# A change to a kernel

A Trainium2 kernel in raw Bass. Each change is traced through the code before it is run; then its result is given, and at the end why.

## The inputs

From the reference program:

~~~python
D_MODEL = 2048
BATCH = 1
SEQ = 256
DEPTH = 1
MIX_WIDTH = D_MODEL
GLA_HEADS = 4
GLA_DV = MIX_WIDTH // 2 // GLA_HEADS
GLA_DK = GLA_DV // 2
GLA_GATE_RANK = 16
GLA_GATE_TAU = 16.0
GLA_CHUNK = 64
DIL_HEADS = 8
DIL_DH = (MIX_WIDTH - GLA_HEADS * GLA_DV) // DIL_HEADS
DIL_PATTERNS = ((128, 1), (512, 4), (2048, 16))
DIL_BLOCK = 128
REL_BUCKETS = 32
REL_MAX_DIST = 2048
FFN_HIDDEN = -(-8 * D_MODEL // (3 * 256)) * 256
RMS_EPS = 1e-6
NEG_INF = -1e30
SPLIT_SIZES = (
    GLA_HEADS * GLA_DK,
    GLA_HEADS * GLA_DK,
    GLA_HEADS * GLA_DV,
    GLA_HEADS * GLA_DV,
    GLA_GATE_RANK,
    DIL_HEADS * DIL_DH,
    DIL_HEADS * DIL_DH,
    DIL_HEADS * DIL_DH,
)
N_IN = sum(SPLIT_SIZES)
DEPTH_2 = 2
RET_HEADS = 4
RET_HEAD_DIM = D_MODEL // 2 // RET_HEADS
RET_WIDTH = RET_HEADS * RET_HEAD_DIM
CONV_WIDTH = D_MODEL - RET_WIDTH
CONV_K = 3
RET_CHUNK = 128
EVEN_IN = 4 * RET_WIDTH + 4 * CONV_WIDTH
ATTN_HEAD_DIM = 64
ATTN_KV_HEADS = ATTN_Q_HEADS // 8
def setup_inputs(seed=0):
    out = dict(first_inputs(seed))
    for name, value in second_inputs(seed + 1).items():
        if name != "x":
            out[name + "_2"] = value
    return out
def setup_inputs(seed=0):
    import zlib
    import numpy as np
    out = dict(_drawn_inputs(seed))
    spreads = {}
    factors = {'gla_onorm_g': 5.053,
     'q_norm_g': 8.0,
     'k_norm_g': 8.0,
     'norm2_g': 3.307,
     'ev_norm_w_2': 3.147,
     'od_norm_w_2': 8.0,
     'od_q_norm_w_2': 8.0,
     'od_k_norm_w_2': 8.0,
     'od_sinks_2': 118.665}
    for name, (base, spread) in spreads.items():
        noise = np.random.default_rng([zlib.crc32(name.encode()), seed]).standard_normal(out[name].shape)
        drawn = base * np.exp(spread * noise) if base else spread * noise
        out[name] = __import__('jax').numpy.asarray(drawn.astype(out[name].dtype))
    for name, factor in factors.items():
        out[name] = (out[name] * factor).astype(out[name].dtype)
    return out
~~~

## The kernel

This version passes the check below. Parts that the changes do not touch are left out, as marked.

~~~python
from contextlib import ExitStack
import numpy as np
import concourse.bass as bass
from concourse import mybir
S, D = 256, 2048
KT = D // 128
NR, NS, LEAD = 4, 3, 2
SINGLE = 8
UW = 1024
COLS = {}
# ... lines 11 to 17 stand in the diff
    return at
NSMALL = columns()
XPARTS = ((0, 1), (1, 2), (2, 4), (4, 6), (6, 8), (8, 12), (12, 16))
XPIECES = ((0, 1), (1, 2)) + tuple((kt, kt + 2) for kt in range(2, KT, 2))
NORMS = ("n1", "n2", "nev", "nod")
# ... lines 23 to 75 left out
    for kind, j in (("oq", 0), ("oq", 1), ("og", 0), ("oq", 2), ("og", 1), ("oq", 3), ("og", 2), ("og", 3)):
# ... lines 77 to 100 left out
EMPTIED_BY_DVE = ("vb", "va", "add", "up", "cu")
WORK = {"cut": (1.06, 1.22, 0), "xsplit": (.9, .9, 0), "sq": (1.65, 0, 0), "norm": (0, 2.4, 0),
# ... lines 103 to 105 left out
        "gret": (1.27, 0, 0), "cc": (1.27, 0, 0), "cb": (1.27, 0, 0), "cg": (1.27, 1.2, 0), "up": (0, 1.5, 0),
        "hturn": (0, 1.78, 0), "hmix": (.63, .69, 0), "add": (0, 1.3, 0), "xturn": (.95, .96, .45),
        "mix": (.6, .69, .45), "cmix": (.63, .69, 0), "cg_mul": (0, .69, 0), "conv": (0, 1.35, 0),
        "cu": (0, 1.45, 0), "aqk": (0, 1.35, .4), "aexp": (1.3, 0, 0), "apt": (.49, 0, .33), "apv": (0, 0, .62),
        "aw": (0, .4, 0), "afin": (0, 1.45, 0), "turn": (0, .75, 0),
        "xsent": (.95, .9, 0), "msent": (.85, .8, 0), "g_gate": (0, .7, .4), "g_min": (0, .7, 0), "g_e": (1.06, 1.1, 0),
        "g_ln": (1.06, 0, 0), "g_g": (0, 1.2, 0), "g_scan": (0, 1.2, 0), "g_l": (0, 1.9, 0), "g_ek": (.63, 0, 0),
        "g_eb": (1.06, 0, 0), "g_en": (1.06, 0, 0), "g_ei": (.63, 0, 0), "g_kd": (0, .7, 0), "g_kq": (0, 3.1, 0),
        "g_kturn": (.6, 0, .45), "g_at": (0, .7, .9), "g_state": (0, .7, .9), "g_o": (1.2, 0, 1.3),
# ... lines 115 to 121 stand in the diff
class Plan:
    def __init__(self, blocks, units):
        self.order, self.said, self.there, self.norms, self.emptied = [], set(), {}, 0, set()
        self.lanes = {"first": [], "att": [], "fin": [], "post": []}
        self.pause = dict.fromkeys(self.lanes, 0)
        self.now, self.through, self.end = 0.0, {"act": 0.0, "dve": 0.0}, {}
        self.turns, self.own, self.place, self.before = [], 0, {}, {}
# ... lines 129 to 131 left out
    def say(self, *p):
        assert p not in self.said, p
        self.said.add(p)
        self.order.append(p)
        act, dve, pe = WORK.get(p[0], (0, 0, 0))
        if p[:2] == ("move", "qk"):
            act, dve = 2.06, 0
        self.now += pe
        if p[0] in ("cut", "cg", "hmix", "xturn", "mix", "cmix", "xsplit", "xsent", "msent"):
            self.work("act", act)
            self.through["dve"] = max(self.through["dve"], self.through["act"])
            self.work("dve", dve)
        else:
            self.work("act", act)
            self.work("dve", dve)
        self.end[p] = max(self.through[x] for x, n in (("act", act), ("dve", dve)) if n) if act + dve else self.now
        if p[0] in ("xturn", "mix", "hmix", "cmix", "xsent", "msent"):
            for i in range(2):
                self.there[(p[1], p[2] + i)] = p
        if p[0] == "xsplit":
            for kt in range(p[2], p[3]):
                self.there[(p[1], kt)] = p
        if p[0] == "norm":
            self.norms += 1
        if p[0] in ("oq_turn", "oapt", "oqk"):
            self.ring += [p] * (3 if p[0] == "oqk" else 1)
        if p[0] in EMPTIED_BY_ACT + EMPTIED_BY_DVE:
            self.emptied.add(p[-1])
# ... lines 160 to 167 left out
    def made(self, *p):
        for _ in range(6):
            if self.end[p] <= self.now:
                break
            yield 1
# ... lines 173 to 203 left out
        say, units = self.say, self.units
# ... lines 205 to 236 left out
        for lo, hi in XPIECES:
# ... lines 238 to 250 left out
        say, kind, a = self.say, b.done[0], b.done[1:]
# ... lines 252 to 293 left out
        elif kind in ("va", "sr", "gate", "rv", "cc", "cb"):
# ... lines 295 to 372 left out
        self.before[p] = there[-ring] if len(there) >= ring else None
# ... lines 374 to 377 left out
        while self.before[p] and self.before[p] not in self.said:
# ... lines 379 to 417 left out
    def dilated(self):
        self.say("bias_load", 0)
        self.say("bias_load", 1)
        yield 2
        yield from self.dilated_heads()
# ... lines 423 to 429 stand in the diff
    def od_quad(self, g):
        say = self.say
        yield from self.free(3)
        yield from self.room("dve", 1.0)
        say("oqk", g)
        yield 1
        yield from self.made("oqk", g)
        yield from self.room("dve", 1.0)
        say("omax", g)
        yield 1
        yield from self.made("omax", g)
        for i in range(4):
            yield from self.room("act", .6)
            say("oexp", g, i)
            yield 2
            if i % 2:
                yield from self.made("oexp", g, i)
                yield from self.free(1)
# ... lines 448 to 456 stand in the diff
    def od_gate(self, g):
        while not any(p[:2] == ("og", g // 2) for p in self.said):
            yield 1
        yield from self.room("dve", 1.0)
        self.say("ogate", g)
        yield 1
        yield from self.turned_and_sent("msent", "M5", 2 * g, "o", g)
# ... lines 464 to 487 left out
        say = self.say
# ... lines 489 to 526 left out
        say = self.say
# ... lines 528 to 540 left out
class Once:
    def __init__(self, e):
        self.e, self.seen = e, {}
    def wait_ge(self, sem, value):
        if self.seen.get(sem.num, 0) < value:
            self.e.wait_ge(sem, value)
            self.seen[sem.num] = value
class Steps:
    def __init__(self, sem):
        self.sem, self.n = sem, 0
    def mark(self, ins):
        self.n += 1
        ins.then_inc(self.sem, 1)
        return self.sem, self.n
def program(nc, t, out):
    f32, f32r, i32 = mybir.dt.float32, mybir.dt.float32r, mybir.dt.int32
# ... lines 557 to 563 left out
    place, count = {}, {}
    for p in plan.order:
        place[p] = count.get(p[0], 0)
        count[p[0]] = place[p] + 1
    def nth(*p):
# ... lines 569 to 576 stand in the diff
            turn[p], n_act = len(turn), n_act + 1
            emptied[p] = ("act", n_act)
        elif p[0] in by_dve:
            turn[p], n_dve = len(turn), n_dve + 1
            emptied[p] = ("dve", n_dve)
        elif p[0] == "oqk":
# ... lines 583 to 591 left out
        elif p[0] in EMPTIED_BY_DVE:
# ... lines 593 to 596 left out
    opened = {p: n + 1 for n, p in enumerate(opens)}
# ... lines 598 to 604 left out
        elif p[0] in ("afin", "oqk"):
# ... lines 606 to 620 left out
    with ctx:
        def sb(name, shape, dt=f32):
            return ctx.enter_context(nc.sbuf_tensor(name, shape, dt))
        def sem(name):
            return ctx.enter_context(nc.semaphore(name))
# ... lines 626 to 634 left out
        A1 = sb("A1", [128, 6144])
# ... lines 636 to 639 left out
        PB = sb("PB", [128, 4, 384])
        st = sb("st", [128, 512])
        bias = sb("bias", [128, 1024])
# ... lines 643 to 649 left out
        s_raw = [sem(f"s_raw{i}") for i in range(NR + SINGLE // 2)]
        s_xt, s_x = [sem(f"s_xt{i}") for i in range(len(XPARTS))], [sem(f"s_x{i}") for i in range(4)]
        s_first, s_warm, s_warmed = sem("s_first"), sem("s_warm"), sem("s_warmed")
        s_n1, s_small, s_rel, s_w2, s_dec = sem("s_n1"), sem("s_small"), sem("s_rel"), sem("s_w2"), sem("s_dec")
        s_bw, s_br, s_out = sem("s_bw"), [sem("s_br0"), sem("s_br1")], sem("s_out")
        s_tail, s_added = sem("s_tail"), sem("s_added")
        s_hi, s_lo, s_mul = sem("s_hi"), sem("s_lo"), sem("s_mul")
        s_bank, s_bank_act, s_bank_dve = sem("s_bank"), sem("s_bank_act"), sem("s_bank_dve")
        s_read_act, s_read_dve = sem("s_read_act"), sem("s_read_dve")
        s_pv, s_ob_act, s_ob_dve = sem("s_pv"), sem("s_ob_act"), sem("s_ob_dve")
        s_split = sem("s_split")
        s_turn, s_sent = sem("s_turn"), sem("s_sent")
        s_send, s_fetch = [sem("s_send0"), sem("s_send1")], [sem(f"s_fetch{i}") for i in range(4)]
        s_sq, s_nsum = sem("s_sq"), sem("s_nsum")
        s_root = sem("s_root")
        s_act_step, s_dve_step, s_pool_step = sem("s_act_step"), sem("s_dve_step"), sem("s_pool_step")
        s_qk_sq, s_qk_sum, s_qk_norm = sem("s_qk_sq"), sem("s_qk_sum"), sem("s_qk_norm")
        s_max, s_exp, s_gated = sem("s_max"), sem("s_exp"), sem("s_gated")
        s_g_e, s_g_ln, s_g_one, s_g_scan, s_g_l = (sem(f"s_g_{n}") for n in ("e", "ln", "one", "scan", "l"))
        s_g_ek, s_g_eb, s_g_en, s_g_ei, s_g_kd, s_g_kq = (sem(f"s_g_{n}") for n in ("ek", "eb", "en", "ei", "kd", "kq"))
        s_g_sq, s_g_sum, s_g_n = sem("s_g_sq"), sem("s_g_sum"), sem("s_g_n")
        s_rope, s_r_sq, s_r_sum, s_r_n = sem("s_rope"), sem("s_r_sq"), sem("s_r_sum"), sem("s_r_n")
        s_on_norm, s_orope = sem("s_on_norm"), sem("s_orope")
        s_conv, s_cg, s_cmix = sem("s_conv"), sem("s_cg"), sem("s_cmix")
# ... lines 674 to 680 stand in the diff
        def C(name, a=0, b=None):
            lo, hi = COLS[name]
            return small[:, lo + a:hi if b is None else lo + b]
        ident, one = C("ident"), C("one")
        def bank(*p):
            return MB[turn[p] % 3]
        def full(*p):
            return s_bank, turn[p] + 1
# ... lines 689 to 693 left out
        def moved(*p):
            by, n = emptied[p]
            return emptied_by[by], n
# ... lines 697 to 734 left out
        mx = st[:, 80:144].rearrange("p (h t) -> p h t", t=2)
# ... lines 736 to 741 left out
        nsink = st[:, 352:384]
# ... lines 743 to 776 left out
        dec_t = bias[:, :].rearrange("p (h t) -> p h t", h=4)
        cgT = PB[:, :, 0:256]
        rO = AW[:, 0:512].rearrange("p (g d) -> p g d", d=256)
        qo = A1[:, 0:2048].rearrange("p (r h t) -> p r h t", r=2, h=4)
        ko = A1[:, 2048:3072].rearrange("p (h t) -> p h t", h=4)
        vo = A1[:, 3072:3584].rearrange("p (t n) -> p t n", t=2)
        kdup = A1[:, 3584:4608].rearrange("p (t h c d) -> p t h c d", t=2, h=4, c=2)
        so = A2[:, 0:2048].rearrange("p (r t n) -> p r t n", r=2, t=2)
        tab = {"k": A2[:, 2048:2304].rearrange("p (a k e n) -> p a k e n", a=2, k=2, e=2),
# ... lines 786 to 796 stand in the diff
            groups = 4 if x == "k" else 8
            def halves(z):
                return z[:, 0:64 * groups].rearrange("p (g e n) -> p g e n", g=groups, e=2)
            tables = [tab["k" if x == "k" else "q"][:, i, k].unsqueeze(1).to_broadcast([128, groups, 2, 32])
# ... lines 801 to 923 left out
        def tensor(e):
# ... lines 925 to 930 left out
            for p in plan.order:
# ... lines 932 to 937 left out
                elif kind == "mul":
# ... lines 939 to 941 left out
                    hi, lo = acts_of(b.acts)
# ... lines 943 to 1012 left out
                elif kind == "oq_turn":
                    on.wait_ge(s_orope, nth("on_rope", *a))
# ... lines 1015 to 1018 left out
                elif kind == "bias":
                    on.wait_ge(s_rel, 48)
                    on.wait_ge(*bank_free(*p))
                    e.matmul(bank(*p)[0:8, 0:384], rel, oh, start=True, stop=True).then_inc(s_bank, 1)
# ... lines 1023 to 1040 left out
                elif kind == "oqk":
                    g, j = a[0], a[0] // 2
                    on.wait_ge(*moved("oq_turn", j, 1))
                    on.wait_ge(*moved("ok_turn", 1))
                    for i in range(3):
                        on.wait_ge(*bank_free("oqk", g, i))
                    on.wait_ge(ob_by[ob_free[p][0]], ob_free[p][1])
                    for i in (0, 2):
                        heads = [(od_bank(g, n), qo[rows_of(n), j % 2, 2 * (g % 2) + n // 2, :],
# ... lines 1050 to 1052 left out
                        for n, (o, q, k) in enumerate(heads):
                            e.matmul(o[:, 128:384], q[:, 128:256], k[:, 0:256], start=True,
                                     stop=True).then_inc(s_pv if i + n == 3 else s_bank, 1)
                elif kind == "oapt":
                    g, i = a
# ... lines 1058 to 1070 stand in the diff
                        for n in (i, i + 1):
                            e.matmul(OB[rows_of(n), 128 * i:128 * i + 256], v[:, 0, :], od_turned(n)[0],
                                     start=True, stop=False, skip_group_check=True)
                        for n in (i, i + 1):
                            last = e.matmul(OB[rows_of(n), 128 * i + 128:128 * i + 256], v[:, 1, :], od_turned(n)[1],
                                            start=False, stop=True, skip_group_check=True)
                    last.then_inc(s_pv, 1)
                elif kind == "apt":
                    on.wait_ge(s_exp, nth("aexp", *a))
                    on.wait_ge(s_small, 32)
                    on.wait_ge(*bank_free(*p))
                    L, o = prob(*a), bank(*p)
# ... lines 1083 to 1085 left out
                elif kind == "apv":
                    h = a[1]
                    on.wait_ge(*moved("apt", *a))
# ... lines 1089 to 1092 left out
                    T = turned("apt", *a)
# ... lines 1094 to 1097 left out
                    e.matmul(o1, T[:, 256:384], v[:, 1, :], start=False, stop=True).then_inc(s_pv, 1)
                elif kind == "g_gate":
                    on.wait_ge(*moved(*find("gates")))
# ... lines 1101 to 1120 left out
                elif kind == "g_state":
                    on.wait_ge(*moved("g_kturn"))
# ... lines 1123 to 1129 left out
                elif kind == "g_o":
                    k, h2 = gparts[a[0]]
                    src = (Z if k == 0 else K)[:, 0:512]
                    on.wait_ge(*moved("g_at", k))
                    on.wait_ge(ob_by[ob_free[p][0]], ob_free[p][1])
                    if k == 1:
                        on.wait_ge(*moved("g_state", h2))
# ... lines 1137 to 1143 left out
                    last.then_inc(s_pv, 1)
# ... lines 1145 to 1156 left out
                elif kind == "r_pv":
                    h = a[0]
                    on.wait_ge(*moved("r_s", h))
# ... lines 1160 to 1164 left out
                    e.matmul(OB[:, 256:512], T[:, 256:384], v[:, 1, :], start=False, stop=True).then_inc(s_pv, 1)
# ... lines 1166 to 1171 left out
        def scalar(e):
            on = Once(e)
            steps = Steps(s_act_step)
# ... lines 1175 to 1179 left out
            def copy(o, i, scale=1.0):
                return e.activation(o, i, AF.Copy, scale=scale)
# ... lines 1182 to 1185 left out
            for p in plan.order:
# ... lines 1187 to 1197 left out
                elif kind in ("xturn", "mix"):
                    hi, kt = acts_of(a[0])[0], a[1]
                    gain = gain_of(p)
                    v = bank(*p)[:, :].rearrange("p (k t) -> p k t", k=2)
                    on.wait_ge(*full(*p))
# ... lines 1203 to 1210 left out
                elif kind in ("xsent", "msent"):
                    hi, kt, gain = acts_of(a[0])[0], a[1], gain_of(p)
                    on.wait_ge(*split_free(a[0]))
                    on.wait_ge(s_small, 32)
                    if a[0] == "M5":
                        on.wait_ge(s_oprod, a[3] + 1)
                        copy(hi[:, kt:kt + 2, :], od_product(a[3]).rearrange("p (c t) -> p c t", c=2)).then_inc(s_split, 1)
# ... lines 1218 to 1222 left out
                elif kind == "xsplit":
                    on.wait_ge(s_n1, 16)
                    on.wait_ge(s_xt[[lo <= a[1] < hi for lo, hi in XPARTS].index(True)], 16)
# ... lines 1226 to 1228 left out
                elif kind == "hmix":
# ... lines 1230 to 1232 left out
                    copy(mh[:, kt:kt + 2, :], hT[:, 2 * h:2 * h + 2, :]).then_inc(s_split, 1)
                elif kind == "cmix":
                    kt, h = a[1], a[3]
                    on.wait_ge(s_cg_mul, nth("cg_mul", a[2], h))
                    on.wait_ge(*split_free("M4"))
                    copy(mh[:, kt:kt + 2, :], yc[:, 2 * h:2 * h + 2, :]).then_inc(s_split, 1)
# ... lines 1239 to 1289 left out
                elif kind == "gates":
                    on.wait_ge(*product(a[-1]))
                    copy(gaT[:, :], banks(a[-1])[0][0:32, 0:256]).then_inc(s_read_act, 1)
                elif kind == "sr":
                    on.wait_ge(*product(a[-1]))
                    on.wait_ge(s_sent, sents[last_sent("msent", "M0", 14)])
# ... lines 1296 to 1302 left out
                elif kind == "aexp":
                    which, h = a
                    L = prob(which, h)
                    on.wait_ge(s_max, nth("aqk", *a))
                    for kb, (lo, hi) in enumerate(((0, 128), (128, 384))):
                        last = e.activation(L[:, lo:hi], L[:, lo:hi], AF.Exp, bias=mx[:, h, kb:kb + 1],
                                            accum_out=sm[:, h, kb:kb + 1])
                    last.then_inc(s_exp, 1)
                elif kind == "oexp":
# ... lines 1312 to 1319 stand in the diff
                    last.then_inc(s_oexp, 1)
                elif kind == "oapt":
# ... lines 1322 to 1328 stand in the diff
                               sents[last_sent("msent", "M4", 6)])
                    copy(od_product(a[0]), OB[:, :]).then_inc(s_ob_act, 1)
                elif kind == "apt":
                    on.wait_ge(*full(*p))
                    on.wait_ge(*turned_free(*p))
                    copy(turned(*p), bank(*p)[:, 0:384]).then_inc(s_bank_act, 1)
                elif kind == "g_e":
                    on.wait_ge(s_g_e, 1)
                    s_n = steps.mark(act(E, E, AF.Exp))
                elif kind == "g_ln":
                    on.wait_ge(*s_n)
                    act(E, E, AF.Ln, bias=one).then_inc(s_g_ln, 1)
                elif kind == "g_ek":
                    on.wait_ge(s_g_l, 1)
                    act(kdT, kdT, AF.Exp, scale=1.0 / 16).then_inc(s_g_ek, 1)
                elif kind == "g_eb":
                    on.wait_ge(s_g_l, 2)
                    act(E, M, AF.Exp, scale=1.0 / 16).then_inc(s_g_eb, 1)
                elif kind == "g_en":
                    act(K, M, AF.Exp, scale=-1.0 / 16).then_inc(s_g_en, 1)
                elif kind == "g_ei":
                    act(qi, by_block(Z)[:, :, 1, :], AF.Exp, scale=1.0 / 16).then_inc(s_g_ei, 1)
                elif kind == "g_kturn":
                    on.wait_ge(*full(*p))
                    on.wait_ge(s_pv, opened[("apv", "d", 7)])
                    copy(kd, bank(*p)[:, :].rearrange("p (h d) -> p h d", h=4)).then_inc(s_bank_act, 1)
                elif kind == "g_o":
                    n = a[0]
                    on.wait_ge(s_pv, opened[p])
                    on.wait_ge(*aw_free("g_o", 0))
                    copy(gT[n], OB[:, :]).then_inc(s_ob_act, 1)
                    on.wait_ge(s_ob_act, ob_n[p])
                    on.wait_ge(*moved("g_at", 1))
# ... lines 1362 to 1373 left out
                elif kind == "gret":
                    on.wait_ge(*product(a[-1]))
                    on.wait_ge(s_sent, sents[last_sent("xsent", "X2")])
                    evacuate(sgr[:, :, 512 * a[0]:512 * a[0] + 512], a[-1], AF.Silu)
                elif kind == "r_pv":
                    h = a[0]
                    on.wait_ge(s_pv, opened[p])
                    on.wait_ge(*aw_free(*p))
                    on.wait_ge(s_g_n, 4)
                    copy(AW[:, 0:512], OB[:, :]).then_inc(s_ob_act, 1)
# ... lines 1384 to 1387 left out
                elif kind in ("cc", "cb"):
# ... lines 1389 to 1392 left out
                    elif j:
                        on.wait_ge(*left("cg", 0, j - 1))
# ... lines 1395 to 1403 left out
                elif kind in ("ok_evac", "oq_evac"):
# ... lines 1405 to 1409 left out
                    else:
                        on.wait_ge(s_dup, 2)
                        if a[0]:
                            on.wait_ge(*full("oq_turn", a[0] - 1, 1))
                    evacuate(T3, b)
                elif kind == "on_sq":
# ... lines 1416 to 1419 left out
                    else:
                        width = 512
                        on.wait_ge(*taken(find("oq_evac", a[0])[-1]))
                        on.wait_ge(s_orope, nth("on_rope", a[0] - 1 if a[0] else "k", 1))
                    on.wait_ge(*flip_free(p))
                    act(w3(W1)[:, :, 0:width], T3[:, :, 0:width], AF.Square).then_inc(s_on_sq, 1)
                elif kind == "ok_turn":
                    k = a[0]
                    on.wait_ge(*full(*p))
                    copy(ko[:, :, 128 * k:128 * k + 128],
                         bank(*p)[:, :].rearrange("p (h t) -> p h t", h=4)).then_inc(s_bank_act, 1)
                elif kind == "oq_turn":
                    j, k = a
                    on.wait_ge(*full(*p))
                    on.wait_ge(s_sent, sents[last_sent("xsent", "X3")])
                    if j >= 2:
                        on.wait_ge(s_pv, opened[("oqk", 2 * (j - 2) + 1)])
                    copy(qo[:, j % 2, :, 128 * k:128 * k + 128],
                         bank(*p)[:, :].rearrange("p (h t) -> p h t", h=4)).then_inc(s_bank_act, 1)
# ... lines 1439 to 1447 left out
        def vector(e):
            on = Once(e)
            steps = Steps(s_dve_step)
            conv_done = (s_conv, 0)
            def tt(o, a, b, op):
                return e.tensor_tensor(o, a, b, op)
            def stt(o, a, s, b, op0, op1):
                return e.scalar_tensor_tensor(out=o, in0=a, scalar=s, in1=b, op0=op0, op1=op1)
            def ts1(o, i, s, op):
                return e.tensor_scalar(o, i, s, None, op)
            def reduce(o, i, op, negate=False):
                return e.tensor_reduce(o, i, AX, op, negate=negate)
# ... lines 1460 to 1474 left out
            for p in plan.order:
# ... lines 1476 to 1574 left out
                elif kind == "hturn":
                    i, b = a
                    on.wait_ge(*taken(find("up", i)[-1]))
                    if i:
                        on.wait_ge(s_split, splits[("hmix",) + hmixes[i - 1]])
# ... lines 1580 to 1597 left out
                elif kind == "norm":
# ... lines 1599 to 1601 left out
                    reduce(nsum, ss, ALU.add).then_inc(s_nsum, 1)
# ... lines 1603 to 1612 left out
                elif kind == "add":
                    b = a[0]
                    j = blocks[b].done[1]
                    if b == len(blocks) - 1:
                        on.wait_ge(s_tail, 1)
                        c = x[:, 0, 512 * j:512 * j + 512]
                        tt(c, banks(b)[0][:, :], c, ALU.add).then_inc(s_added, 1)
# ... lines 1620 to 1633 left out
                elif kind == "qk_sum":
# ... lines 1635 to 1638 left out
                    reduce(rs[:, 0:8], AW[:, :].rearrange("p (g d) -> p g d", d=128), ALU.add).then_inc(s_qk_sum, 1)
                elif kind == "qk_root":
                    root(rs[:, 0:8], rs[:, 0:8], 8, 128, (s_qk_sum, nth(*p)))
                elif kind == "qk_norm":
                    v = W0.rearrange("p (g d) -> p g d", d=128)
                    on.wait_ge(s_root, roots[("qk_root",) + a])
                    tt(v, v, rs[:, 0:8].unsqueeze(2).to_broadcast([128, 8, 128]), ALU.mult).then_inc(s_qk_norm, 1)
# ... lines 1646 to 1662 left out
                elif kind == "gates":
                    on.wait_ge(*full(*p))
                    on.wait_ge(*taken(a[-1]))
                    tt(gaT[:, :], gaT[:, :], bank(*p)[0:32, 0:256], ALU.mult).then_inc(s_bank_dve, 1)
                elif kind == "bias":
                    on.wait_ge(*full(*p))
                    tt(rows, bank(*p)[0:8, 0:384], lnn, ALU.add).then_inc(s_bank_dve, 1)
                elif kind == "aqk":
                    which, h = a
                    L, n = prob(which, h), nth(*p)
                    on.wait_ge(*full(*p))
                    if n > 4:
                        before = [q for q in plan.order if q[0] == "aqk"][n - 5]
                        on.wait_ge(*full("apt", *before[1:]))
                    on.wait_ge(s_br[h % 2], 32 * (h // 2) + 32)
                    stt(L, bank(*p)[:, 0:384], 128 ** -0.5, bias[:, 384 * (h % 2):384 * (h % 2) + 384][:, ::-1],
                        ALU.mult, ALU.add).then_inc(s_bank_dve, 1)
                    on.wait_ge(*moved(*p))
                    reduce(mx[:, h:h + 1, 0:1], L[:, 0:128].unsqueeze(1), ALU.max, True)
                    reduce(mx[:, h:h + 1, 1:2], L[:, 128:384].unsqueeze(1), ALU.max, True).then_inc(s_max, 1)
# ... lines 1683 to 1712 stand in the diff
                    on.wait_ge(s_exp, nth("aexp", which, 2 * g + 1))
                    weight = steps.mark(e.reciprocal(ri[:, hs, :], sm[:, hs, :]))
                elif kind == "ogate":
                    g, j = a[0], a[0] // 2
                    hs = slice(4 * g, 4 * g + 4)
                    on.wait_ge(s_oexp, nth("oexp", g, 3))
                    on.wait_ge(*steps.mark(tt(sm[:, hs, :], sm[:, hs, :], es[:, hs, :], ALU.add)))
                    on.wait_ge(*steps.mark(e.reciprocal(ri[:, hs, :], sm[:, hs, :])))
# ... lines 1721 to 1723 left out
                    tt(AW[:, 512:1024].rearrange("p (t h d) -> p t h d", t=2, h=4),
# ... lines 1725 to 1727 left out
                elif kind == "afin":
                    which, g = a
                    hs = slice(2 * g, 2 * g + 2)
                    on.wait_ge(s_pv, opened[("apv", which, 2 * g + 1)])
                    on.wait_ge(*weight)
                    on.wait_ge(*aw_free(*p))
                    tt(AW[:, 0:512].rearrange("p (g d) -> p g d", d=128), OB[:, :].rearrange("p (g d) -> p g d", d=128),
                       ri[:, hs, :].rearrange("p h t -> p (h t)").unsqueeze(2).to_broadcast([128, 4, 128]),
                       ALU.mult).then_inc(s_ob_dve, 1)
                elif kind == "g_gate":
                    on.wait_ge(*full(*p))
                    on.wait_ge(s_pv, opened[("apv", "d", 7)])
# ... lines 1740 to 1744 left out
                    last.then_inc(s_bank_dve, 1)
                elif kind == "g_min":
                    on.wait_ge(*moved("g_gate", 1))
                    s_n = steps.mark(ts1(M, Z, 0.0, ALU.min))
                elif kind == "g_e":
                    on.wait_ge(*s_n)
                    stt(E, M, 2.0, Z, ALU.mult, ALU.subtract).then_inc(s_g_e, 1)
# ... lines 1752 to 1754 left out
                elif kind == "g_scan":
                    on.wait_ge(s_g_one, 1)
                    on.wait_ge(*s_n)
                    e.tensor_tensor_scan(Z, K, M, 0.0, ALU.mult, ALU.add).then_inc(s_g_scan, 1)
                elif kind == "g_l":
                    Zc = Z.rearrange("p (c t) -> p c t", t=128)
                    causal = steps.mark(e.tensor_copy(C("tril").bitcast(i32), C("tril")))
                    on.wait_ge(s_g_scan, 1)
                    on.wait_ge(s_pv, opened[("apv", "d", 7)])
                    Z0 = by_block(Z)[:, :, 0, :]
                    tt(kdT, Z0[:, :, 127:128].to_broadcast([128, 4, 128]), Z0, ALU.subtract).then_inc(s_g_l, 1)
                    tt(M.rearrange("p (c t) -> p c t", t=128), Zc, Zc[:, :, 63:64].to_broadcast([128, 8, 128]),
                       ALU.subtract).then_inc(s_g_l, 1)
                elif kind == "g_kd":
# ... lines 1769 to 1771 left out
                    tt(kdT, by_block(A2[:, 1024:2048])[:, :, 0, :], kdT, ALU.mult).then_inc(s_g_kd, 1)
                elif kind == "g_kq":
# ... lines 1774 to 1782 left out
                    stt(A2[:, 0:1024], A2[:, 0:1024], 128 ** -0.5, E, ALU.mult, ALU.mult).then_inc(s_g_kq, 1)
                elif kind == "g_at":
                    on.wait_ge(*full(*p))
# ... lines 1786 to 1789 left out
                    tt(dst.bitcast(i32).rearrange("p (h t) -> p h t", h=4),
                       bank(*p)[:, :].bitcast(i32).rearrange("p (h t) -> p h t", h=4),
                       C("tril").bitcast(i32).unsqueeze(1).to_broadcast([128, 4, 128]), ALU.bitwise_and
                       ).then_inc(s_bank_dve, 1)
                elif kind == "g_state":
                    on.wait_ge(*full(*p))
                    e.tensor_copy(state[:, 512 * a[0]:512 * a[0] + 512], bank(*p)[:, :]).then_inc(s_bank_dve, 1)
                elif kind == "g_sum":
                    m = a[0]
                    on.wait_ge(s_g_sq, m + 1)
                    reduce(rg[m], (Z if m % 2 == 0 else K)[:, 512:1024].rearrange("p (g d) -> p g d", d=256),
                           ALU.add).then_inc(s_g_sum, 1)
                elif kind == "g_root":
                    root(st[:, 420:428], st[:, 420:428], 8, 256, (s_g_sum, 4))
                elif kind == "g_n":
# ... lines 1805 to 1808 left out
                    on.wait_ge(s_pv, opened[("g_o", min(m + 2, 3))])
                    on.wait_ge(*moved("g_state", h2))
# ... lines 1811 to 1815 left out
                elif kind == "on_rope":
                    on.wait_ge(s_tables, 1 if a[0] == "k" else 2)
                    k = a[1]
                    on.wait_ge(s_on_norm, nth(*p))
                    if nth(*p) > 1:
                        on.wait_ge(s_orope, nth(*p) - 1)
                    v, crossed, (cos, sin) = rope_of(a[0], k)
                    on.wait_ge(*steps.mark(tt(crossed, v[:, :, ::-1, :], sin, ALU.mult)))
                    on.wait_ge(*steps.mark(tt(v, v, cos, ALU.mult)))
# ... lines 1825 to 1847 left out
                elif kind == "r_s":
                    h = a[0]
                    T = turned(*p)
# ... lines 1851 to 1882 left out
                elif kind == "conv":
# ... lines 1884 to 1889 left out
                    def cw(tap):
# ... lines 1891 to 1902 left out
                    for sem_n in in_place("cg", 0, j):
# ... lines 1904 to 1941 left out
        def gpsimd(e):
            on = Once(e)
            steps = Steps(s_pool_step)
            for p in plan.order:
                kind, a = p[0], p[1:]
                if kind == "bias":
                    on.wait_ge(*moved(*p))
                    e.dma_start(t["rows"], rows).then_inc(s_bw, 16)
                elif kind == "bias_load":
                    h = a[0]
                    on.wait_ge(s_bw, 16)
                    if h >= 2:
                        on.wait_ge(*moved("aqk", "d", h - 2))
# ... lines 1955 to 1958 left out
                elif kind == "g_g":
                    on.wait_ge(s_pv, opened[("apv", "d", 7)])
                    on.wait_ge(*steps.mark(e.memset(K, 1.0)))
# ... lines 1962 to 2051 left out
        blk.vector(vector)
        blk.tensor(tensor)
def constants():
    f = np.float32
    i = np.arange(128)
# ... lines 2057 to 2065 stand in the diff
        return [g(a).astype(f).reshape(2, 128, d // 2).transpose(1, 0, 2).reshape(128, -1) for g in (np.cos, np.sin)]
    c["evcos"], c["evsin"] = angles(256)
    cos, sin = (z.reshape(128, 2, 1, 32) for z in angles(64))
    c["odcos"] = np.concatenate([cos, cos], 2).reshape(128, 128)
    c["odsin"] = np.concatenate([-sin, sin], 2).reshape(128, 128)
    c["one"] = np.ones((128, 1), f)
    log_g = np.log(f(1.0) - f(2.0) ** (f(-5.0) - np.arange(4, dtype=f))).astype(f).astype(np.float64)
    d0 = np.where(k >= j, k - j, 0)
    dec = np.stack([np.concatenate([np.where(k >= j, np.exp(g * d0), 0.0), np.exp(g * (128 + k - j))], 1)
                    for g in log_g], 1)
    dist = np.arange(384) - 128
    safe = np.maximum(dist, 1)
    large = 16 + (np.log(safe / 16) / np.log(2048 / 16) * 16).astype(np.int64)
# ... lines 2079 to 2084 left out
def kernel(x, norm1_g, w_in, gla_gate_w2, gla_gate_b, gla_onorm_g, q_norm_g, k_norm_g, rel_bias, w_out, norm2_g,
# ... lines 2086 to 2094 left out
    def quarters(a):
        return np.tile(np.asarray(a).reshape(4, 32).T, (4, 1))
    c, dec, oh, lnn = constants()
    c.update(n1=col(norm1_g, 16), n2=col(norm2_g, 16), nev=col(ev_norm_w_2, 16), nod=col(od_norm_w_2, 16),
             on=col(gla_onorm_g, 2), qg=quarters(q_norm_g), kg=quarters(k_norm_g), gb=col(gla_gate_b, 4),
             cw=np.asarray(ev_conv_w_2)[0].reshape(3, 8, 128).transpose(2, 1, 0).reshape(128, 24),
             sink=row(od_sinks_2), qn2=row(od_q_norm_w_2), kn2=row(od_k_norm_w_2))
# ... lines 2102 to 2122 left out
~~~

## The check

Each version is built for the chip and then run in the instruction-level simulator with its race detector on. The run must end, and the outputs must be finite and agree with the reference within bounds. A version can fail by a data race, a semaphore race, a deadlock, NaN or inf, wrong values, a read of memory that it has not written, or a refusal by the build. The simulator fills memory that was never written with NaN and refuses most reads of bytes that still belong to an earlier tile.

## Change 1, to the kernel above

~~~diff
--- before.py
+++ after.py
@@ -11,7 +11,7 @@
 def columns():
     at = 0
     for name, n in (("ident", 128), ("n1", 16), ("n2", 16), ("nev", 16), ("nod", 16), ("on", 2), ("qg", 4),
-                    ("kg", 4), ("gb", 4), ("cw", 24), ("sink", 32), ("qn2", 64), ("kn2", 64), ("tril", 128),
+                    ("kg", 4), ("gb", 4), ("cw", 24), ("sink", 32), ("qn2", 64), ("kn2", 64), ("tril", 128), ("low", 128),
                     ("band", 384), ("evcos", 256), ("evsin", 256), ("odcos", 128), ("odsin", 128), ("one", 1)):
         COLS[name] = (at, at + n)
         at += n
@@ -115,7 +115,7 @@
         "g_sum": (0, .7, 0), "g_root": (0, 2.2, 0), "g_n": (0, .9, 0), "r_s": (0, .85, .65), "r_pv": (1.2, 0, .65),
         "r_sum": (0, .7, 0), "r_root": (0, 2.2, 0), "r_n": (0, .9, 0), "eq_evac": (1.27, 0, 0),
         "eq_rope": (0, 2.2, 0), "ok_evac": (1.27, .3, 0), "oq_evac": (1.27, 0, 0), "on_sq": (1.05, 0, 0),
-        "oqk": (0, 2.2, 1.75), "omax": (0, 2.25, 0), "oexp": (1.28, 0, 0), "oapt": (.62, 0, .45), "oapv": (.6, 0, 1.6),
+        "oqk": (0, 2.9, 1.75), "omax": (0, 1.6, 0), "oexp": (1.17, 0, 0), "oapt": (.36, .84, .45), "oapv": (.6, 0, 1.6),
         "ogate": (0, 1.05, 0), "on_sum": (0, 1.2, 0), "on_root": (0, 2.2, 0), "on_norm": (0, 1.4, 0), "on_rope": (0, 2.15, 0),
         "ok_dup": (0, .8, 0), "ok_turn": (.6, 0, .45), "oq_turn": (.6, 0, .45), "og": (1.27, 0, 0)}
 SLOT = 1.36
@@ -423,7 +423,7 @@
         self.lanes["att"].append(self.gla())
     def od_heads(self, j):
         for g in (2 * j, 2 * j + 1):
-            while g >= 2 and ("oapt", g - 2, 2) not in self.said:
+            while g >= 2 and ("oapt", g - 2, 1) not in self.said:
                 yield 1
             self.spawn(self.od_quad(g))
             yield 12
@@ -448,9 +448,7 @@
                 say("oapt", g, i // 2)
         self.spawn(self.od_gate(g))
         yield 1
-        say("oapt", g, 2)
-        yield 1
-        yield from self.made("oapt", g, 2)
+        yield from self.made("oapt", g, 1)
         while g >= 2 and ("msent", "M5", 2 * g - 4, "o", g - 2) not in self.said:
             yield 1
         say("oapv", g)
@@ -569,8 +567,8 @@
         return place[p] + 1
     def find(*start):
         return next(p for p in plan.order if p[:len(start)] == start)
-    by_act = ("apt", "g_kturn", "ok_turn", "oq_turn", "oapt")
-    by_dve = ("xturn", "mix", "gates", "bias", "aqk", "g_gate", "g_at", "g_state", "r_s")
+    by_act = ("apt", "g_kturn", "ok_turn", "oq_turn")
+    by_dve = ("xturn", "mix", "gates", "bias", "aqk", "g_gate", "g_at", "g_state", "r_s", "oapt")
     turn, emptied, n_act, n_dve = {}, {}, 0, 0
     for p in plan.order:
         if p[0] in by_act:
@@ -674,7 +672,7 @@
         s_hturn, s_hmix = sem("s_hturn"), sem("s_hmix")
         s_flip, s_move, s_diag, s_cg_mul = sem("s_flip"), sem("s_move"), sem("s_diag"), sem("s_cg_mul")
         s_on_sq, s_on_sum, s_tables, s_dup = sem("s_on_sq"), sem("s_on_sum"), sem("s_tables"), sem("s_dup")
-        s_omax, s_oexp, s_oprod = sem("s_omax"), sem("s_oexp"), sem("s_oprod")
+        s_omax, s_oexp, s_oprod, s_own = sem("s_omax"), sem("s_oexp"), sem("s_oprod"), sem("s_own")
         emptied_by = {"act": s_bank_act, "dve": s_bank_dve}
         reader = {"act": s_read_act, "dve": s_read_dve}
         ob_by = {"act": s_ob_act, "dve": s_ob_dve}
@@ -786,11 +784,13 @@
                "q": A2[:, 2304:2560].rearrange("p (a k e n) -> p a k e n", a=2, k=2, e=2)}
         PO = [PT[:, :, :].rearrange("p i n -> p (i n)")[:, 0:512], bias[:, 0:512], bias[:, 512:1024]]
         def od_probs(g):
-            return A1[:, 4608:6144].rearrange("p (h n) -> p h n", h=4) if g % 2 else PB
+            return A1[:, 4608:5632].rearrange("p (h n) -> p h n", h=4) if g % 2 else PB[:, :, 0:256]
         def od_product(g):
             return TE[:, :] if g % 2 else AW[:, 0:512]
         def od_bank(g, i):
             return bank("oqk", g, i) if i < 3 else OB
+        def od_halves(z):
+            return z.rearrange("p (h c t) -> p c h t", h=2, c=2)
         def od_turned(h):
             return PO[h // 2][:, 256 * (h % 2):256 * (h % 2) + 256], PO[2][:, 128 * h:128 * h + 128]
         def rope_of(x, k):
@@ -1058,13 +1058,13 @@
                     on.wait_ge(s_oexp, nth("oexp", g, 1 if i == 0 else 3))
                     on.wait_ge(s_small, 32)
                     on.wait_ge(*bank_free(*p))
-                    tiles = [(h, c) for h in (2 * i, 2 * i + 1) for c in range(2)] if i < 2 else [(h, 2) for h in range(4)]
+                    tiles = [(h, c) for h in (2 * i, 2 * i + 1) for c in range(2)]
                     four(lambda c: bank(*p)[:, 128 * c:128 * c + 128],
                          lambda c: od_probs(g)[:, tiles[c][0], 128 * tiles[c][1]:128 * tiles[c][1] + 128]).then_inc(s_bank, 1)
                 elif kind == "oapv":
                     g = a[0]
                     on.wait_ge(s_dup, 1)
-                    on.wait_ge(*moved("oapt", g, 2))
+                    on.wait_ge(*moved("oapt", g, 1))
                     on.wait_ge(ob_by[ob_free[p][0]], ob_free[p][1])
                     v = vo[:, :, 64 * (g // 2):64 * (g // 2) + 64]
                     for i in (0, 2):
@@ -1312,8 +1312,9 @@
                     g, i = a
                     h, hs = 4 * g + i, slice(4 * g, 4 * g + 4)
                     on.wait_ge(s_omax, nth("omax", g))
-                    for kb, (lo, hi) in enumerate(((0, 128), (128, 384))):
-                        last = e.activation(od_probs(g)[:, i, lo:hi], od_probs(g)[:, i, lo:hi], AF.Exp, bias=mx[:, h, kb:kb + 1],
+                    for kb in range(2):
+                        c = od_probs(g)[:, i, 128 * kb:128 * kb + 128]
+                        last = e.activation(c, c, AF.Exp, bias=mx[:, h, kb:kb + 1], scale=64 ** -0.5,
                                             accum_out=sm[:, h, kb:kb + 1])
                     if i == 3:
                         last = act(es[:, hs, :], es[:, hs, :], AF.Exp)
@@ -1322,7 +1323,7 @@
                     g, i = a
                     on.wait_ge(*full(*p))
                     on.wait_ge(s_pv, opened[("oapv", g - 1) if g else ("r_pv", 3)])
-                    copy(PO[i], bank(*p)[:, :]).then_inc(s_bank_act, 1)
+                    copy(od_halves(PO[i])[:, 0], od_halves(bank(*p)[:, :])[:, 0]).then_inc(s_own, 1)
                 elif kind == "oapv":
                     on.wait_ge(s_pv, opened[p])
                     on.wait_ge(s_sent, sents[("msent", "M5", 2 * a[0] - 4, "o", a[0] - 2)] if a[0] > 1 else
@@ -1683,30 +1684,46 @@
                 elif kind == "oqk":
                     g = a[0]
                     if g >= 2:
-                        on.wait_ge(*full("oapt", g - 2, 2))
+                        on.wait_ge(*full("oapt", g - 2, 1))
                     elif g == 1:
                         on.wait_ge(s_pv, opened[("r_pv", 3)])
                     else:
                         on.wait_ge(s_sent, sents[last_sent("msent", "M4", 6)])
                         on.wait_ge(*full("apt", "d", 7))
-                    for i in range(4):
-                        if i < 3:
-                            on.wait_ge(*full(*p, i))
-                        else:
-                            on.wait_ge(s_pv, opened[p])
-                        stt(od_probs(g)[:, i, :], od_bank(g, i)[:, 0:384], 64 ** -0.5, C("band"), ALU.mult,
-                            ALU.add).then_inc(s_bank_dve if i < 3 else s_ob_dve, 1)
+                    own = {}
+                    for i in range(5):
+                        if i < 4:
+                            if i < 3:
+                                on.wait_ge(*full(*p, i))
+                            else:
+                                on.wait_ge(s_pv, opened[p])
+                            own[i] = steps.mark(tt(od_probs(g)[:, i, :], od_bank(g, i)[:, 0:256], C("band", 0, 256), ALU.add))
+                        if i:
+                            n = i - 1
+                            on.wait_ge(*own[n])
+                            e.copy_predicated(od_probs(g)[:, n, 128:256], C("band", 256, 384).bitcast(i32),
+                                              od_bank(g, n)[:, 256:384]).then_inc(s_bank_dve if n < 3 else s_ob_dve, 1)
                 elif kind == "omax":
                     g = a[0]
                     hs = slice(4 * g, 4 * g + 4)
                     on.wait_ge(*moved("oqk", g, 2))
                     on.wait_ge(s_ob_dve, ob_n[("oqk", g)])
-                    reduce(mx[:, hs, 0:1], od_probs(g)[:, :, 0:128], ALU.max, True)
-                    on.wait_ge(*steps.mark(reduce(mx[:, hs, 1:2], od_probs(g)[:, :, 128:384], ALU.max, True)))
-                    on.wait_ge(*steps.mark(tt(mx[:, hs, :], mx[:, hs, :],
-                                              nsink[:, hs].unsqueeze(2).to_broadcast([128, 4, 2]), ALU.min)))
+                    on.wait_ge(*steps.mark(reduce(mx[:, hs, :], od_probs(g).rearrange("p h (c n) -> p h c n", c=2),
+                                                  ALU.max, True)))
+                    on.wait_ge(*steps.mark(stt(mx[:, hs, :], mx[:, hs, :], 64 ** -0.5,
+                                               nsink[:, hs].unsqueeze(2).to_broadcast([128, 4, 2]), ALU.mult, ALU.min)))
                     tt(es[:, hs, :], mx[:, hs, :], C("sink", 4 * g, 4 * g + 4).unsqueeze(2).to_broadcast([128, 4, 2]),
                        ALU.add).then_inc(s_omax, 1)
+                elif kind == "oapt":
+                    g, i = a
+                    on.wait_ge(*full(*p))
+                    on.wait_ge(s_pv, opened[("oapv", g - 1) if g else ("r_pv", 3)])
+                    both = od_halves(bank(*p)[:, :])[:, 1]
+                    low = C("low").unsqueeze(1).to_broadcast([128, 2, 128])
+                    stt(PO[2][:, 256 * i:256 * i + 256].rearrange("p (h t) -> p h t", h=2), both, -1.0, low, ALU.mult,
+                        ALU.mult)
+                    on.wait_ge(s_own, nth(*p))
+                    stt(od_halves(PO[i])[:, 1], low, 1.0, both, ALU.add, ALU.mult).then_inc(s_bank_dve, 1)
                 elif kind == "aw":
                     which, g = a
                     hs = slice(2 * g, 2 * g + 2)
@@ -2057,9 +2074,9 @@
     c = {"ident": np.eye(128, dtype=f)}
     j, k = i[:, None], i[None, :]
     c["tril"] = np.where(j <= k, -1.0, 0.0).astype(f)
+    c["low"] = c["tril"]
     cur = np.where(k <= j, 0.0, -1e30)
-    prev = np.where(k > j, 0.0, -1e30)
-    c["band"] = np.concatenate([cur, prev, cur], 1).astype(f)
+    c["band"] = np.concatenate([cur, np.zeros((128, 128)), np.where(k <= j, 1.0, 0.0)], 1).astype(f)
     def angles(d):
         inv = f(1.0) / (f(10000.0) ** (np.arange(0, d, 2, dtype=f) / f(d)))
         a = (np.arange(S, dtype=f)[:, None] * inv[None, :]).astype(f).astype(np.float64)
~~~

### Trace

1. The hunks in order.
   - `columns()`: new 128-column constant `low` in `small`.
   - `WORK`: new plan costs for `oqk`, `omax`, `oexp`, `oapt`.
   - `od_heads`, `od_quad`: the third `oapt` goes; later steps key on `("oapt", g, 1)`.
   - `by_act`/`by_dve`: `oapt` bank release moves from `s_bank_act` to `s_bank_dve`.
   - New semaphore `s_own`.
   - `od_probs` shrinks from 384 to 256 columns a head; new view `od_halves`.
   - TensorE: two `oapt` groups of four tiles; `oapv` waits for `moved("oapt", g, 1)`.
   - ScalarE: `oexp` on two 128-column chunks with scale 1/8; `oapt` copies only half 0.
   - VectorE: `oqk` becomes add plus `copy_predicated`; `omax` one reduce; a new `oapt` branch.
   - Constants: `low`, and a `band` of causal mask, zeros and a 0/1 mask.

2. Is merging two key chunks sound? Query block 1 scores are `o[:,128:384]`: columns 128:256 against key block 0, 256:384 against block 1. The old masks kept `k > j` in block 0 and `k <= j` in block 1. For j=0 that is 127 + 1 keys, for j=64 it is 63 + 65, for j=127 it is 0 + 128. The sets are disjoint in k and together exactly 128, so one chunk holds them all.

3. `oqk` on VectorE. The `tt` adds `C("band", 0, 256)`: -1e30 above the diagonal in chunk 0, zero in chunk 1. `copy_predicated` then overwrites chunk 1 where the mask word is nonzero. 1.0 seen as int32 is 0x3f800000, 0.0 is zero, so current-block scores land where `k <= j`. Each operation has one PSUM input and writes SBUF.
   Trip i=0: only head 0's add. Trip i=1: head 1's add, then `own[0]` is waited and head 0's copy signals. Trip 3 waits `opened[p]`, adds from OB, then copies head 2. Trip 4: only head 3's copy, signalling `s_ob_dve`. That is three `s_bank_dve` and one `s_ob_dve`, as before. Each release follows the bank's last read, and the same-engine write-after-write has its semaphore.

4. May probabilities be overwritten early? For g>=2 the wait is `full("oapt", g - 2, 1)`. TensorE increments `s_bank` after the last transpose group, which reads heads 2 and 3; group 0 was earlier on TensorE. MATMULs complete in program order, so the old reads are done.

5. `omax` and `oexp`. The reduce takes [128,4,2,128] to [128,4,2], negated. Then `stt` forms min(-max/8, -sink) into the same `mx`, with marks between. The activation is exp(x/8 + mx), the same value as scaling beforehand. The masked -1e30 becomes -1.25e29, exponent zero. `accum_out` sums 128 entries, all the allowed keys in chunk 1.

6. The split after the transpose. Tiles are (2i,0), (2i,1), (2i+1,0), (2i+1,1). `od_halves` takes h=2, c=2, t=128, so `[:, 0]` is the chunk-0 pair and `[:, 1]` the chunk-1 pair. Partition is now key and column is query. `low` is -1 where key <= query. `both * -1 * low` keeps current-block keys in PO[2] columns 256i..256i+255, which are heads 2i and 2i+1. `(low + 1) * both` keeps previous-block keys in PO[i]. `od_turned` reads 256 columns of PO[h//2] for key block 0 and 128 columns of PO[2] for block 1, which matches `oapv`.

7. Why not reuse `tril`? The `g_l` step converts `tril` in place to integers, so its float meaning is lost. `low` is another column range, put into `c` under that name. Packing and load lines are left out; the names match `COLS`. The growth is 512 bytes per partition.

8. Who orders the PO writes? ScalarE and VectorE both wait `s_pv` for `("oapv", g - 1)`, or `("r_pv", 3)` at g=0, so the old readers of PT and `bias` are finished; r_s on VectorE fed r_pv 3. ScalarE writes half 0, VectorE half 1 and PO[2], which are disjoint bytes.
   Does `moved("oapt", g, 1)` cover ScalarE's copies? The final `stt` waits `on.wait_ge(s_own, nth(*p))` before signalling. For g=0, i=0 the value is 1; for g=0, i=1 it is 2; with eight groups the last would be 16. ScalarE makes one increment per `oapt` in plan order, so both halves and the bank release are covered.

9. Can the bank collide? ScalarE's copy and VectorE's first `stt` both begin after `full(*p)`, and both read the same bank on all partitions, different columns. `s_own` is waited only before the second `stt`, so nothing orders these two reads. The Trainium skill's PSUM page says even ScalarE-read against VectorE-read on one bank and quadrant raises `PSUM_COLLISION` on the chip. It does not say how the simulator's detector counts two reads. As a data race in the ordinary sense, two reads of unchanged, disjoint columns change no value; TensorE's next write is held by `s_bank_dve`, after both. This stays the open danger.

10. Can the move of `oapt` to VectorE deadlock? VectorE waits for ScalarE's copy of the same plan entry, and that copy needs TensorE's fill and `oapv` of g-1. If `oapv(g-1)` came after `oapt(g, 0)` in the plan, VectorE would wait ahead, as ScalarE already did. `od_quad` of g starts at least one `yield 12` after g-1, while `oapv(g-1)` comes after its own `oapt` 1. The lane dispatcher is left out, so the interleaving cannot be computed. One `oapt` fewer puts `oapv` earlier. No printed cycle appears.

11. Do references to the removed `("oapt", g, 2)` remain? `od_heads`, `od_quad`, `oqk` and `oapv` all name index 1 now. PO[2] was the third copy's target and is now written by VectorE in both halves before `oapv`.

12. Weighing. Arithmetic, masks, buffer reuse and semaphore counts close. The riskiest access is VectorE's first `stt` beside ScalarE's copy in one bank; the values are protected by `on.wait_ge(s_own, nth(*p))` before the release, but concurrent reading is not excluded. If the detector counts read against read as a bank conflict, the failure is a race. Since both are reads with no writer near, a pass is forecast somewhat more likely.

Verdict before the run: it passes the check (chance of passing: 62 in 100).

### Result

The version failed with a data race.

~~~text
PsumBankConflict: PSUM bank conflict (core 0): DVE READ(m0) and the earlier Activation READ(m0) both use PSUM bank 5, partitions 0-31, and nothing orders them: the earlier instruction is Activation instruction #1070 and engine DVE is only synchronized with Activation instructions through #1068.
Prior Instruction I-4277 : ACT Activation wait:S[s_bank]>=43 out=[dt.float32@PT_set:[[768, 128], [256, 2], [1, 128]]] in=[dt.float32@m0_set:[[512, 128], [256, 2], [1, 128]], 0, 1, 0] func=ActivationFunctionType.Copy  update:S[s_own]++1
Current Instruction I-7468 : DVE TensorScalarPtr wait:S[s_bank]>=43 out=[dt.float32@bias_set+512:[[1024, 128], [1, 256]]] in=[dt.float32@m0_set+128:[[512, 128], [256, 2], [1, 128]], -1, dt.float32@small_set+518:[[1799, 128], [0, 2], [1, 128]]] op0=AluOpType.mult reverse0=False op1=AluOpType.mult reverse1=False apply_transpose=False is_tensor_scalar_addr=False is_scalar_tensor_tensor=True is_tensor_tensor_scan=False negate_second_output=False 
~~~

## Trying a fix

Step 9 found it: VectorE's first `stt`, I-7468, and ScalarE's `copy`, I-4277, read bank 5 after `s_bank` >= 43. VectorE is synchronized only through #1068, not #1070. Its `s_own` wait must precede both `stt` reads; no other printed pair repeats the slip.

~~~diff
--- before.py
+++ after.py
@@ -1719,9 +1719,9 @@
                     on.wait_ge(*full(*p))
                     on.wait_ge(s_pv, opened[("oapv", g - 1) if g else ("r_pv", 3)])
+                    on.wait_ge(s_own, nth(*p))
                     both = od_halves(bank(*p)[:, :])[:, 1]
                     low = C("low").unsqueeze(1).to_broadcast([128, 2, 128])
                     stt(PO[2][:, 256 * i:256 * i + 256].rearrange("p (h t) -> p h t", h=2), both, -1.0, low, ALU.mult,
                         ALU.mult)
-                    on.wait_ge(s_own, nth(*p))
                     stt(od_halves(PO[i])[:, 1], low, 1.0, both, ALU.add, ALU.mult).then_inc(s_bank_dve, 1)
                 elif kind == "aw":
~~~

ScalarE increments `s_own` when its copy completes, so both VectorE reads of the bank now follow that copy, and `s_bank_dve` still releases the bank after all three reads. No count or space total changes. The wait already existed in the same plan entry, so moving it adds no cycle. What remains is a fault later in the odd layer that the stop hid, such as wrong values from the new masks; the trace's arithmetic speaks against that. Chance of passing: 88 in 100.

The patched version passed the check.

The run confirms that waiting for ScalarE's copy before VectorE's first `stt` ends the bank conflict, and that no fault hidden behind it fails the check; the patched version was not run on a chip. The patch cures the fault with no more order than the bank needs. It gives up the overlap of ScalarE's copy with the first `stt`. The split between the engines and the rest of the change stay.

## Why change 1 failed

The case is decided by the rule on the PSUM page of the Trainium skill: the unit is the bank and the 32-partition quadrant, and two engines' reads count against each other even at disjoint columns. Before the change ScalarE alone read the whole bank, with `copy(PO[i], bank(*p)[:, :]).then_inc(s_bank_act, 1)`, so no second reader needed ordering. On a chip the skill page reports `PSUM_COLLISION`, status 1004 and mostly wrong data for colliding reads if the two overlap in time; this kernel was not run there.

The trace in hindsight. Step 9 found the place and the pair, and gave the skill's rule that decides the case. It kept the danger open, but weighed it down because two reads "of unchanged, disjoint columns change no value". The same skill page denies that: colliding readers mostly get wrong data, at disjoint columns too.

Step 12 repeats the error: `on.wait_ge(s_own, nth(*p))` in its old place puts ScalarE's copy before the bank's release, but it does not order that copy's read against the read of the first `stt`, so the values are not protected. Step 8 is right about bytes, the `s_own` counts and the release, but bytes are not the unit for PSUM between two engines. The mask, reduction and scale arithmetic in steps 2, 5 and 6 holds: the patched version keeps it and passes.

To carry over. When a change lets two engines access the same PSUM bank and 32-partition quadrant, reads included, check that a semaphore orders the accesses themselves; disjoint columns, or a wait placed after one of the accesses, do not help.
